# A change to a kernel

A Trainium2 kernel in raw Bass. Each change is traced through the code before it is run; then its result is given, and at the end why.

## The inputs

From the reference program:

~~~python
D_MODEL = 1024
BATCH = 1
SEQ = 128
DEPTH = 2
DEC_BATCH = 1
DEC_SEQ = 256
PAST_LEN = 128
GRID_W = 64
D_CONV = D_MODEL // 4
D_HYENA = D_MODEL // 4
D_ATTN = D_MODEL - D_CONV - D_HYENA
DIFF_DK = 64
N_HEADS = D_ATTN // (2 * DIFF_DK)
DIFF_DV = 2 * DIFF_DK
IN_COLS = 2 * D_CONV + 3 * D_HYENA + 3 * D_ATTN
CONV_WIDTH = 31
SHORT_WIDTH = 3
HYENA_ORDER = 2
HYENA_EMB = 17
HYENA_BANDS = (HYENA_EMB - 1) // 2
HYENA_HIDDEN = 64
HYENA_MIN_DECAY = math.log(1e-2) / 1.5
HYENA_MAX_DECAY = math.log(1e-2) / 0.3
N_EXPERTS = 64
TOP_K = 8
N_GROUPS = 8
TOPK_GROUPS = 4
GROUP_SCORE_TOP = 2
D_EXPERT = 256
D_SHARED = 256
ROUTED_SCALE = 2.5
EXPERT_BLOCK = 128
Q_BLOCK = 128
ROPE_BASE = 10000.0
EPS = 1e-6
N_MOD = 6
kernel_name = 'diff_hymba_flow_step'
~~~

The reference program's inputs, by name, type and shape:

~~~text
x_prompt: float32 [1, 128, 1024]
x_sample: float32 [1, 256, 1024]
cache_k: float32 [1, 2, 4, 128, 128]
cache_v: float32 [1, 2, 4, 128, 128]
c: float32 [1, 1024]
c_ctx: float32 [1024]
w_mod: float32 [2, 1024, 6144]
b_mod: float32 [2, 6144]
g_pre_mix: float32 [2, 1024]
g_post_mix: float32 [2, 1024]
g_pre_ffn: float32 [2, 1024]
g_post_ffn: float32 [2, 1024]
w_in: float32 [2, 1024, 2816]
w_out: float32 [2, 1024, 1024]
conv_w: float32 [2, 31, 256]
conv_b: float32 [2, 256]
conv_ln_g: float32 [2, 256]
conv_ln_b: float32 [2, 256]
hy_short_w: float32 [2, 3, 768]
hy_short_b: float32 [2, 768]
hy_w1: float32 [2, 17, 64]
hy_b1: float32 [2, 64]
hy_w2: float32 [2, 64, 64]
hy_b2: float32 [2, 64]
hy_freq: float32 [2, 64]
hy_w3: float32 [2, 64, 1024]
hy_bias: float32 [2, 2, 256]
lam_q1: float32 [2, 64]
lam_k1: float32 [2, 64]
lam_q2: float32 [2, 64]
lam_k2: float32 [2, 64]
subln_g: float32 [2, 128]
router_w: float32 [2, 1024, 64]
router_b: float32 [2, 64]
exp_w_gate: float32 [2, 64, 1024, 256]
exp_w_up: float32 [2, 64, 1024, 256]
exp_w_down: float32 [2, 64, 256, 1024]
sh_w_gate: float32 [2, 1024, 256]
sh_w_up: float32 [2, 1024, 256]
sh_w_down: float32 [2, 256, 1024]
~~~

## The kernel

This version passes the check below. Parts that the changes do not touch are left out, as marked.

~~~python
import math
from contextlib import ExitStack
import concourse.bass as bass
from concourse import mybir
F32 = mybir.dt.float32
F32R = mybir.dt.float32r
ALU = mybir.AluOpType
ACT = mybir.ActivationFunctionType
AX = mybir.AxisListType.X
P = 128
DM = 1024
KD = DM // P
DEPTH = 2
NT = 3
TOK = NT * P
# ... lines 16 to 23 left out
NE = 64
DE = 256
# ... lines 26 to 31 left out
NPC = 6
BIG = 1.0e30
REPL = -3.0e38
# ... lines 35 to 63 left out
    def do(self, ins, sem):
        self.sig(ins, sem)
        self.wait(sem)
def build(nc, I, O):
    lam_init = [0.8 - 0.6 * math.exp(-0.3 * l) for l in range(DEPTH)]
    with ExitStack() as ctx:
        def sb(name, shape, dt=F32, c=ctx):
            return c.enter_context(nc.sbuf_tensor(name, shape, dt))
        X = sb("X", [P, NT, DM])
        with ExitStack() as ht:
            HT = sb("HT", [P, KD, TOK], c=ht)
        YH = sb("YH", [P, DM], F32R)
        YL = sb("YL", [P, DM], F32R)
        SCAT = sb("SCAT", [P, 2, TOK], F32R)
        sb("unused", [P, KD * TOK - 2 * DM - 2 * TOK])
        RING = sb("RING", [P, SLOTS * CHW])
        GROW = sb("GROW", [P, 2, DM])
# ... lines 81 to 88 left out
        SCR = sb("SCR", [P, 1088])
        RSM = sb("RSM", [P, 200])
        NRD = sb("NRD", [P, 1], mybir.dt.int32)
        IDX = sb("IDX", [P, 2], mybir.dt.int32)
        h_rows = nc.dram_tensor("h_rows", [TOK, DM], F32, kind="Internal").ap()
        PASSED = sb("PASSED", [1, 32])
        with ExitStack() as mx:
# ... lines 96 to 102 left out
            KS = sb("KS", [P, NT, 2, 2, 256], c=mx)
            QT = sb("QT", [P, NH, TOK], c=mx)
            KT = sb("KT", [P, NH, 512], c=mx)
            VC = sb("VC", [P, NH, P], c=mx)
# ... lines 107 to 113 stand in the diff
            WDH = sb("WDH", [P, 2, 2, 512], F32R, c=me)
            WDL = sb("WDL", [P, 2, 2, 512], F32R, c=me)
            EH = sb("EH", [P, 2, KD, P], F32R, c=me)
            EL = sb("EL", [P, 2, KD, P], F32R, c=me)
            AH = sb("AH", [P, 2, P], F32R, c=me)
            AL = sb("AL", [P, 2, P], F32R, c=me)
            SEL_ = sb("SELT", [P, NT, P], F32R, c=me)
            RHE = sb("RHE", [P, NT, 4], F32R, c=me)
            RH = sb("RH", [P, NT, NE, 2], F32R, c=me)
        RS3 = SCR[:, 0:192].rearrange("p (t e) -> p t e", t=NT)
        SEL = SCR[:, 192:384].rearrange("p (t e) -> p t e", t=NT)
        MAX8 = SCR[:, 384:576].rearrange("p (t g e) -> p t g e", t=NT, g=8)
        WTOK = SCR[:, 576:768].rearrange("p (t e) -> p t e", t=NT)
        SELM = SCR[:, 768:960].rearrange("p (t e) -> p t e", t=NT)
        MSK = SCR[:, 960:1024]
        REP = SCR[:, 1024:1088]
        GSC = RSM[:, 0:24].rearrange("p (t g) -> p t g", t=NT)
        CM1 = RSM[:, 24:88].rearrange("p (i j) -> p i j", i=8)
        CM2 = RSM[:, 88:152].rearrange("p (i j) -> p i j", i=8)
        RNK, PEN, TOP = RSM[:, 152:160], RSM[:, 160:168], RSM[:, 168:176]
        SUM = RSM[:, 176:178]
# ... lines 135 to 142 stand in the diff
            return CST[0:rows, a:b]
        def par(name, rows=P):
            a, b = PAR[name]
            return PR[0:rows, a:b]
        ident = cst("ident")
# ... lines 148 to 171 left out
        def piece(q, b):
            if q < 4:
                ks = slice(2 * q, 2 * q + 2)
# ... lines 175 to 185 left out
        class Mix:
            def __init__(self, l):
# ... lines 188 to 191 left out
                self.pe_piece = sem(f"pe_piece_{l}")
# ... lines 193 to 221 left out
                self.a_y = sem(f"a_y_{l}")
                self.y_ready = sem(f"y_ready_{l}")
                self.sc_done = sem(f"sc_done_{l}")
        mixes = [Mix(l) for l in range(DEPTH)]
        (pe_hid, pe_filt, pe_spec, mod_used, mod_half, pe_mod, pe_grow, pe_hT, pe_u, pe_ztr, pe_zspec, pe_conv, pe_ln, pe_qk,
         pe_S, pe_PT, pe_O, pe_OT, pe_y, pe_rt, pe_tk, pe_pos) = map(sem, (
# ... lines 228 to 234 left out
        (d_cond, d_fr, d_arg, d_filt, d_mod, d_ms, d_xn, d_hT, d_u, d_cv, d_sc, d_rope, d_ln, d_zs, d_gate,
         d_max, d_P, d_oms, d_on, d_yms, d_x, d_rt, d_tk, d_pos, d_res, d_lam) = map(sem, (
# ... lines 237 to 240 left out
        K_FILT, K_MOD, K_AU, K_DU, K_CV, K_SC, K_ROPE, K_LN, K_ZS, K_GATE, K_P, K_RT, K_POS = (
# ... lines 242 to 254 left out
        def _(sp):
# ... lines 256 to 281 left out
            def routed(m, l, e, b, before):
                sp.wait_ge(m.w_split, (NPC - 1) * before)
                sp.wait_ge(m.w_split4, before)
# ... lines 285 to 288 left out
            for l in range(DEPTH):
# ... lines 290 to 308 left out
                for t in range(NT):
                    sp.wait_ge(a_tk, 3 * l + t + 1)
                    sp.wait_ge(d_tk, 3 * l + t + 1)
                    sp.dma_start(h_rows[t * P:(t + 1) * P], HTOK[:, t, :]).then_inc(m.h_out, 16)
                routed(m, l, 1, 0, 1)
                sp.wait_ge(d_pos, K_POS * (l + 1))
# ... lines 315 to 317 left out
                with sp.Fori(0, NE // 2 - 1) as i:
                    routed(m, l, 2 * i + 2, 1, 2 * i + 2)
                    routed(m, l, 2 * i + 3, 0, 2 * i + 3)
                with sp.If(rounds > 1):
                    with sp.Fori(1, rounds) as r:
                        with sp.Fori(0, NE // 2) as i:
                            routed(m, l, 2 * i, 1, r * NE + 2 * i)
                            routed(m, l, 2 * i + 1, 0, r * NE + (2 * i + 1))
                sp.wait_ge(m.w_split, rounds * (NE * (NPC - 1)) + (NPC - 1))
                sp.wait_ge(m.w_split4, rounds * NE + 1)
# ... lines 328 to 336 left out
        def _(pool):
# ... lines 338 to 342 left out
            def mixture_pool(l):
# ... lines 344 to 349 left out
                def split(E, b):
                    after(m.w_round, NPC * E + (NPC + 5))
                    src, high, low = piece(4, b)
                    nc.gpsimd.tensor_tensor(low, src, high.bitcast(F32), ALU.subtract).then_inc(m.w_split4, 1)
                def select(E, e, free=True):
# ... lines 355 to 360 left out
                    for t in range(NT):
                        nc.gpsimd.tensor_scalar(SEL_[:, t, :], cst("iota")[:, 0:P], PCOL[:, t:t + 1], None,
                                                ALU.is_equal).then_inc(m.p_sel, 1)
# ... lines 364 to 369 left out
                def step(E, e, b, prev=True, nxt=True, nxt2=True):
                    if nxt2:
                        select(E + 2, e + 2)
                    if prev:
                        after(m.sc_done, E - 1)
                    after(m.d_list, E + 1)
                    nc.gpsimd.tensor_scalar(SCAT[:, b, :], cst("iota"), LST[:, b, 3:4], None, ALU.is_equal).then_inc(m.p_scat, 1)
                    if nxt2:
                        gather(E + 2, b)
# ... lines 379 to 386 stand in the diff
                    gather(E0, 0, free=not first)
                    select(E0 + 1, 1)
                    gather(E0 + 1, 1, free=not first)
                    split(E0, 1)
                    step(E0, 0, 0, prev=False)
                    step(E0 + 1, 1, 1, prev=False)
                    with pool.Fori(1, NE // 2 - 1) as i:
                        step(2 * i + E0, 2 * i, 0)
                        step(2 * i + (E0 + 1), 2 * i + 1, 1)
# ... lines 396 to 401 stand in the diff
                with pool.If(rounds > 1):
                    with pool.Fori(1, rounds) as r:
                        nc.gpsimd.tensor_scalar(POS, POS, -float(P), None, ALU.add).then_inc(m.p_shift, 1)
                        after(m.p_shift, r)
                        a_round(NE * r, False)
# ... lines 407 to 419 left out
        def _(pe):
# ... lines 421 to 427 left out
            def mod_chunk(l, i):
# ... lines 429 to 433 left out
                sec, part = divmod(i, 2)
                for hf in range(2):
                    if part == 0 and sec > 0:
                        pe.wait_ge(a_mod, 12 * l + 2 * sec - 1 + hf)
                    for c in range(4):
                        mm = nc.tensor.matmul(PS[hf][0:2, :], COND[:, 4 * part + c, :], w[:, c, hf * 512:(hf + 1) * 512],
                                              start=(part == 0 and c == 0), stop=(part == 1 and c == 3))
                    if hf == 0:
                        if part == 1:
                            mm.then_inc(mod_half, 1)
                mm.then_inc(mod_used, 1)
                if part == 0 and sec > 0:
                    mod_columns(l, sec - 1)
            def spectra(l, q):
# ... lines 448 to 451 left out
                for part, f in ((0, FA), (1, FB)):
                    if q == 0:
                        w = cst("cf1" if part == 0 else "sf1")
                        mm = nc.tensor.matmul(PS[b + part][:, :], w, f[:, 0, :], start=True, stop=True)
                    else:
                        w = cst("cf2" if part == 0 else "sf2").rearrange("p (t f) -> p t f", t=2)
                        for t in range(2):
                            mm = nc.tensor.matmul(PS[b + part][:, :], w[:, t, (q - 1) * P:q * P], f[:, 1 + t, :],
                                                  start=(t == 0), stop=(t == 1))
                mm.then_inc(pe_spec, 1)
            def gate_rows(l, r):
                for cond in range(2):
                    if cond == 1:
                        pe.wait_ge(a_grow, 4 * (2 * l + r) + 2)
                    for k in range(KD):
                        mm = nc.tensor.matmul(PS[6 + k // 4][:, (k % 4) * P:(k % 4 + 1) * P],
                                              GC[:, r, k, cond:cond + 1].to_broadcast([P, P]), ident,
# ... lines 469 to 502 left out
            def split_down(m, E, hf):
                if hf == 0:
                    pe.wait_ge(m.w_split4, E + 2)
                else:
                    pe.wait_ge(m.w_split, (NPC - 1) * E + 2 * (NPC - 1))
            def mixture_pe(l):
                m = mixes[l]
                for t in range(NT):
                    pe.wait_ge(m.sh_el, t + 1)
                    if t == 0:
                        pe.wait_ge(a_rt, l + 1)
                    for q in range(4):
# ... lines 515 to 530 stand in the diff
                    mm.then_inc(m.sh_at, 1)
                    pe.wait_ge(m.sh_al, t + 1)
                    if t == 0:
                        pe.wait_ge(a_tk, 3 * (l + 1))
                        pe.wait_ge(d_tk, 3 * (l + 1))
                    for hf in range(2):
# ... lines 537 to 542 stand in the diff
                        pe.wait_ge(m.rows_in[b], n)
                    else:
                        pe.wait_ge(m.a_eh, 2 * E + 1)
                        pe.wait_ge(m.d_el, 2 * E + 1)
                    for c in range(4):
                        k = 4 * h + c
                        mm = nc.tensor.transpose(PS[7][:, c * P:(c + 1) * P], XG[:, b, k * P:(k + 1) * P], ident)
                    mm.then_inc(m.pe_rows, 1)
                def lists(E):
                    pe.wait_ge(m.p_sel, NT * E + NT)
# ... lines 553 to 569 stand in the diff
                        pe.wait_ge(m.w_split, (NPC - 1) * E + (NPC + q))
                        if q == 0 or (q == 2 and not nxt):
                            pe.wait_ge(m.a_eh, 2 * E + (q // 2 + 1))
                            pe.wait_ge(m.d_el, 2 * E + (q // 2 + 1))
# ... lines 574 to 588 stand in the diff
                    else:
                        pe.wait_ge(m.y_ready, 2 * E)
                    if nxt2:
                        lists(E + 2)
                    pe.wait_ge(m.d_act, E + 1)
                    for j in range(2):
# ... lines 595 to 601 stand in the diff
                            pe.wait_ge(m.d_al, E + 1)
# ... lines 603 to 608 stand in the diff
                    lists(E0 + 1)
                    pe.wait_ge(m.d_list, E0 + 2)
                    rows(E0, 0, 0, 16 * half + 16)
                    rows(E0, 1, 0, None)
                    step(E0, 0, 16 * half + 16, prev=False)
                    step(E0 + 1, 1, 16 * half + 32)
                    with pe.Fori(1, NE // 2 - 1) as i:
                        step(2 * i + E0, 0, 16 * i + (16 * half + 16))
# ... lines 617 to 623 stand in the diff
                        a_round(NE * r, NE // 2 * r)
            for l in range(DEPTH):
                pe.wait_ge(const_in, 32)
                pe.wait_ge(par_in, 16 * (l + 1))
# ... lines 628 to 635 left out
                for t in range(NT):
# ... lines 637 to 639 left out
                    for half in range(2):
                        mm = nc.tensor.matmul(PS[b + half][:, :], HID[:, 4, t * P:(t + 1) * P],
                                              par("w3", 64)[:, half * 512:(half + 1) * 512], start=True, stop=True)
# ... lines 643 to 656 left out
                for n in range(10):
# ... lines 658 to 661 left out
                    w = RING[:, (i % SLOTS) * CHW + (n % 4) * DM:(i % SLOTS) * CHW + (n % 4 + 1) * DM].rearrange(
# ... lines 663 to 679 left out
                for c in range(2):
                    mm = nc.tensor.matmul(PS[6][:, 0:TOK], cst("mean"), CN[:, c, :], start=(c == 0), stop=(c == 1))
# ... lines 682 to 694 left out
                    mm = nc.tensor.matmul(PS[6][:, 0:TOK], cst("mean"), SG[:, c, :], start=(c == 0), stop=(c == 1))
# ... lines 696 to 804 left out
        def _(act):
            own = Own(act)
            sc = nc.scalar
            def grow(l, r):
                g = GROW[:, :, :].rearrange("t c (q k) -> t c k q", k=KD)
                for cond in range(2):
                    act.wait_ge(pe_grow, 2 * (2 * l + r) + cond + 1)
                    for b in range(2):
                        own.sig(sc.activation(g[:, cond, 4 * b:4 * b + 4, :],
                                              PS[6 + b][:, :].rearrange("t (k q) -> t k q", k=4), ACT.Copy), a_grow)
            def squares(l, r):
                if l + r > 0:
                    act.wait_ge(d_x, 6 * l + 3 * r)
                for t in range(NT):
                    own.wait(a_ss)
                    own.sig(sc.activation(SCR[:, 0:DM], X[:, t, :], ACT.Square, accum_out=ST[:, t:t + 1]), a_ss)
            def features(l, r):
                for k in range(KD):
                    act.wait_ge(pe_hT, 8 * (2 * l + r) + k + 1)
                    own.sig(sc.activation(HT[:, k, 0:P], PS[4 + k % 2][:, 0:P], ACT.Identity,
                                          bias=MODC[:, 3 * r, k, 0:1], scale=ASC[:, r, k, 0:1]), a_hT)
            def y_squares(l, r, ready):
                for t in range(NT):
                    for hf in range(2):
                        ready(t, hf)
                        own.sig(sc.activation(SCR[:, 0:512], PS[2 * t + hf][:, :], ACT.Square,
                                              accum_out=ST[:, 6 + 2 * t + hf:7 + 2 * t + hf]), a_yss)
                        own.wait(a_yss)
            def mixture_act(l):
# ... lines 834 to 836 left out
                def rnd(q, b):
                    src, high, _ = piece(q, b)
                    sc.activation(high, src, ACT.Copy).then_inc(m.w_round, 1)
                def tokens(t):
                    if t == 2:
                        act.wait_ge(m.sh_gu, 1)
                    sc.activation(EH[:, t % 2, :, :], HT[:, :, t * P:(t + 1) * P], ACT.Copy).then_inc(m.sh_eh, 1)
# ... lines 844 to 848 left out
                for n in range(6):
                    if n % 2 == 0:
                        act.wait_ge(pe_tk, 6 * l + n + 1)
                        own.sig(sc.activation(HTOK[:, n // 2, 0:512], PS[n][:, :], ACT.Copy), a_tk)
                    if n < 4:
                        rnd(2 + n, 0)
# ... lines 855 to 863 stand in the diff
                        tokens(2)
                    act.wait_ge(m.sh_at, t + 1)
# ... lines 866 to 871 stand in the diff
                    sc.activation(EH[:, b, 4 * h:4 * h + 4, :].rearrange("p k s -> p (k s)"), PS[7][:, :],
                                  ACT.Copy).then_inc(m.a_eh, 1)
                def step(E, b, raw_n, prev=True, nxt=True):
# ... lines 875 to 895 stand in the diff
                    raws(1, 48 * half + 48)
                    for q in range(NPC):
                        rnd(q, 1)
# ... lines 899 to 905 stand in the diff
                    step(E0 + (NE - 2), 0, 48 * half + (48 * (NE // 2 - 1) + 96))
                    step(E0 + (NE - 1), 1, None, nxt=False)
                    act.wait_ge(m.sc_done, E0 + NE)
                act.wait_ge(m.sh_dn, NT)
                a_round(0, 0)
                with act.If(rounds > 1):
                    with act.Fori(1, rounds) as r:
                        a_round(NE * r, NE // 2 * r)
            act.wait_ge(const_in, 32)
            own.sig(sc.activation(COND[:, :, :].rearrange("p k c -> p (k c)"), cst("cond"), ACT.Sigmoid), a_cond)
            for l in range(DEPTH):
                act.wait_ge(par_in, 16 * (l + 1))
                squares(l, 0)
                for n in range(2):
                    act.wait_ge(d_arg, 8 * l + 4 * (n + 1))
                    own.sig(sc.activation(HID[:, 3 + n, :], HID[:, 2, :], ACT.Sin, scale=2 * math.pi), a_hid)
                act.wait_ge(d_fr, 5 * (l + 1))
                own.sig(sc.activation(ST[:, 34:36], ST[:, 32:34], ACT.Exp), a_lam)
                def mod_rows(sec):
                    for hf in range(2):
# ... lines 926 to 929 left out
                        sc.activation(MROW[:, sec % 2, hf * 512:(hf + 1) * 512], PS[hf][0:2, :], ACT.Copy).then_inc(a_mod, 1)
                mod_rows(0)
                mod_rows(1)
                for q in range(NT):
                    act.wait_ge(pe_spec, NT * l + q + 1)
                    for part in range(2):
                        own.sig(sc.activation(KS[:, q, part, :, :].rearrange("p o n -> p (o n)"),
                                              PS[2 + 2 * (q % 2) + part][:, :], ACT.Copy), a_spec)
# ... lines 938 to 945 left out
                for n in range(19):
# ... lines 947 to 949 left out
                    if n < 4:
                        own.sig(sc.activation(SG[:, n // 2, :], PS[n % 6][:, 0:TOK], ACT.Sigmoid), a_u)
                    elif n < 10:
                        own.sig(sc.activation(RW[:, n - 4, 1:1 + P], PS[n % 6][:, 0:P], ACT.Copy), a_u)
                        own.sig(sc.activation(RW[:, n - 4, 2 + P:2 + P + 256], PS[n % 6][:, P:TOK], ACT.Copy), a_u)
                    else:
                        c, t = divmod(n - 10, 3)
                        if n == 10:
                            act.wait_ge(pe_spec, NT * (l + 1))
                        own.sig(sc.activation(QKV[:, t, 512 * c:512 * (c + 1)], PS[n % 6][:, :], ACT.Copy), a_u)
                for h in range(NH):
                    act.wait_ge(pe_qk, 8 * l + 2 * h + 1)
                    own.sig(sc.activation(QT[:, h, :], PS[(2 * h) % 4][:, 0:TOK], ACT.Copy), a_qk)
                    act.wait_ge(pe_qk, 8 * l + 2 * h + 2)
                    own.sig(sc.activation(KT[:, h, 0:P], PS[(2 * h + 1) % 4][:, 0:P], ACT.Copy), a_qk)
                    own.sig(sc.activation(KT[:, h, 2 * P:4 * P], PS[(2 * h + 1) % 4][:, P:TOK], ACT.Copy), a_qk)
# ... lines 966 to 978 left out
                for i in range(NUN + 2):
                    if i < NUN:
# ... lines 981 to 985 left out
                        for c in range(2):
                            own.sig(sc.activation(EX[:, i % 2, c, 0:kn * P], PS[2 * (i % 2) + c][:, 0:kn * P], ACT.Exp,
                                                  bias=ST[:, 46 + 2 * (i % 2) + c:47 + 2 * (i % 2) + c], scale=DK ** -0.5,
                                                  accum_out=ST[:, 50 + 2 * (i % 2) + c:51 + 2 * (i % 2) + c]), a_exp)
                    if 1 <= i <= NUN:
# ... lines 991 to 993 left out
                        own.sig(sc.activation(PT[:, u % 2, 0:kn * P], PS[4][:, 0:kn * P], ACT.Copy), a_PT)
                        act.wait_ge(pe_O, NUN * l + u + 1)
                        own.wait(a_oss)
                        own.sig(sc.activation(SCR[:, 0:P], PS[5][:, 0:P], ACT.Square,
                                              accum_out=ST[:, 56 + u % 2:57 + u % 2]), a_oss)
                    if i >= 2:
# ... lines 1000 to 1002 left out
                        own.sig(sc.activation(YT[:, 4 + h, t * P:(t + 1) * P], PS[6][:, 0:P], ACT.Identity,
                                              scale=ST[:, 38:39]), a_OT)
                own.wait(a_oss)
                def y_ready(t, hf):
                    act.wait_ge(pe_y, 6 * l + 3 * hf + t + 1)
                y_squares(l, 0, y_ready)
# ... lines 1009 to 1012 left out
                own.sig(sc.activation(RS3, PS[6][:, 0:NT * NE].rearrange("p (t e) -> p t e", t=NT), ACT.Sigmoid), a_rt)
# ... lines 1014 to 1019 left out
        def _(dve):
# ... lines 1021 to 1023 left out
            def normalise(l, r):
                dve.wait_ge(a_ss, 3 * (2 * l + r + 1))
                do(v.tensor_scalar(ST[:, 3:6], ST[:, 0:3], 1.0 / DM, EPS, ALU.mult, ALU.add), d_ms)
# ... lines 1027 to 1029 left out
            def features(l, r):
                for k in range(KD):
                    dve.wait_ge(pe_hT, 8 * (2 * l + r) + k + 1)
                    sig(v.tensor_scalar(HT[:, k, P:TOK], PS[k % 4][:, P:TOK], ASC[:, r, k, 1:2], MODC[:, 3 * r, k, 1:2],
                                        ALU.mult, ALU.add), d_hT)
            def residual(l, r):
                dve.wait_ge(a_yss, 12 * l + 6 * (r + 1))
                s = ST[:, 6:12].rearrange("p (t h) -> p t h", h=2)
                do(v.tensor_tensor(ST[:, 18:21], s[:, :, 0], s[:, :, 1], ALU.add), d_yms)
                do(v.tensor_scalar(ST[:, 12:15], ST[:, 18:21], 1.0 / DM, EPS, ALU.mult, ALU.add), d_yms)
                dve.wait_ge(p_pow, K_POW * l + POW[f"y{r}"])
                dve.wait_ge(a_grow, 4 * (2 * l + r + 1))
                for t in range(NT):
                    c = 0 if t == 0 else 1
                    for hf in range(2):
                        cols = slice(hf * 512, (hf + 1) * 512)
                        do(v.scalar_tensor_tensor(out=SCR[:, cols], in0=PS[2 * t + hf][:, :], scalar=ST[:, 15 + t:16 + t],
# ... lines 1047 to 1080 stand in the diff
                    do(v.tensor_copy(RH[:, c, :, 0], w), d_pos)
                    do(v.tensor_tensor(RH[:, c, :, 1], w, RH[:, c, :, 0].bitcast(F32), ALU.subtract), d_pos)
                    do(v.tensor_copy(RHE[:, c, 2:3], cst("tokid")[:, c:c + 1]), d_pos)
                    do(v.tensor_scalar(RHE[:, c, 3:4], cst("tokid")[:, c:c + 1], 0.0, None, ALU.mult), d_pos)
                dve.wait_ge(pe_pos, l + 1)
                before = PS[7][:, 0:NT * NE].rearrange("p (t e) -> p t e", t=NT)
                do(v.scalar_tensor_tensor(out=POS, in0=before, scalar=256.0, in1=SELM, op0=ALU.mult, op1=ALU.mult), d_pos)
                do(v.tensor_tensor(POS, POS, SELM, ALU.add), d_pos)
                do(v.tensor_scalar(POS, POS, -1.0, None, ALU.add), d_pos)
                do(v.tensor_reduce(RSM[:, 190:191], PS[7][:, NT * NE:(NT + 1) * NE], AX, ALU.max), d_pos)
                do(v.tensor_scalar(RSM[:, 191:192], RSM[:, 190:191], P / 256.0, 1.0, ALU.is_gt, ALU.add), d_pos)
                do(v.tensor_scalar(RSM[:, 192:193], RSM[:, 190:191], 2 * P / 256.0, RSM[:, 191:192], ALU.is_gt, ALU.add), d_pos)
                do(v.tensor_copy(NRD[:, :], RSM[:, 192:193]), d_pos)
            def mixture_dve(l):
                m = mixes[l]
                def split(n, q, b):
                    dve.wait_ge(m.w_round, n)
                    src, high, low = piece(q, b)
                    v.tensor_tensor(low, src, high.bitcast(F32), ALU.subtract).then_inc(m.w_split, 1)
                def tokens(t):
                    dve.wait_ge(m.sh_eh, t + 1)
                    v.tensor_tensor(EL[:, t % 2, :, :], HT[:, :, t * P:(t + 1) * P], EH[:, t % 2, :, :].bitcast(F32),
                                    ALU.subtract).then_inc(m.sh_el, 1)
                dve.wait_ge(kv_out, 32 * (l + 1))
                tokens(0)
                split(1, 0, 0)
                split(2, 1, 0)
                for t in range(NT):
                    dve.wait_ge(pe_tk, 6 * l + 2 * t + 2)
                    sig(v.tensor_copy(HTOK[:, t, 512:1024], PS[2 * t + 1][:, :]), d_tk)
# ... lines 1111 to 1119 stand in the diff
                    v.tensor_tensor(ACTV, PS[6][:, DE:2 * DE], ACTV, ALU.mult).then_inc(m.sh_act, 1)
                    if t == 0:
                        tokens(2)
# ... lines 1123 to 1128 stand in the diff
                    high, low = [x[:, b, 4 * h:4 * h + 4, :].rearrange("p k s -> p (k s)") for x in (EH, EL)]
                    v.tensor_tensor(low, PS[7][:, :], high.bitcast(F32), ALU.subtract).then_inc(m.d_el, 1)
                def lst(E, b, old=True):
                    dve.wait_ge(m.pe_list, E + 1)
# ... lines 1133 to 1135 left out
                    dve.wait_ge(m.d_lcp, E + 1)
                    v.tensor_tensor(LST[:, b, 0:1], LST[:, b, 1:2], LST[:, b, 2:3], ALU.add).then_inc(m.d_lw, 1)
                    v.tensor_copy(IDX[:, b:b + 1], LST[:, b, 3:4]).then_inc(m.d_list, 1)
                def step(E, b, nxt=True, nxt2=True):
# ... lines 1140 to 1148 stand in the diff
                    dve.wait_ge(m.d_lw, E + 1)
                    dve.wait_ge(m.a_sig, E + 1)
                    v.scalar_tensor_tensor(out=ACTV, in0=PS[6][:, 0:DE], scalar=LST[:, b, 0:1], in1=SGM,
                                           op0=ALU.mult, op1=ALU.mult).then_inc(m.d_a1, 1)
                    dve.wait_ge(m.d_a1, E + 1)
                    v.tensor_tensor(ACTV, PS[6][:, DE:2 * DE], ACTV, ALU.mult).then_inc(m.d_act, 1)
                    nsplit(2)
                    dve.wait_ge(m.a_h, E + 1)
                    v.tensor_tensor(AL[:, :, :].rearrange("p j s -> p (j s)"), PS[7][:, 0:DE],
                                    AH[:, :, :].rearrange("p j s -> p (j s)").bitcast(F32), ALU.subtract).then_inc(m.d_al, 1)
                    if nxt2:
                        lst(E + 2, b)
# ... lines 1161 to 1168 stand in the diff
                        lst(E0 + e, e, old=not first)
                    for q in (0, 1, 2, 3, 5):
                        split(NPC * E0 + (NPC + q + 1), q, 1)
                    for h in range(2):
                        rows(E0, h, 0)
                    step(E0, 0)
                    step(E0 + 1, 1)
                    with dve.Fori(1, NE // 2 - 1) as i:
                        step(2 * i + E0, 0)
                        step(2 * i + (E0 + 1), 1)
                    step(E0 + (NE - 2), 0, nxt2=False)
                    step(E0 + (NE - 1), 1, nxt=False, nxt2=False)
                    dve.wait_ge(m.sc_done, E0 + NE)
                a_round(0, True)
                with dve.If(rounds > 1):
                    with dve.Fori(1, rounds) as r:
                        a_round(NE * r, False)
            dve.wait_ge(const_in, 32)
            dve.wait_ge(a_cond, 1)
            do(v.tensor_tensor(COND[:, :, :].rearrange("p k c -> p (k c)"), COND[:, :, :].rearrange("p k c -> p (k c)"),
                               cst("cond"), ALU.mult), d_cond)
            for l in range(DEPTH):
# ... lines 1191 to 1196 left out
                do(v.tensor_reduce(ST[:, 32:34], FW[:, 0:P].rearrange("p (a b) -> p a b", a=2), AX, ALU.add), d_fr)
                for n in range(2):
# ... lines 1199 to 1201 left out
                    do(v.tensor_scalar(HID[:, 0, :], PS[7][0:64, 0:TOK], FRS[:, 0:1], FRS[:, 1 + n:2 + n], ALU.mult, ALU.add), d_arg)
                    do(v.tensor_scalar(HID[:, 1, :], HID[:, 0, :], MAGIC, -MAGIC, ALU.add, ALU.add), d_arg)
                    do(v.tensor_tensor(HID[:, 2, :], HID[:, 0, :], HID[:, 1, :], ALU.subtract), d_arg)
                    do(v.tensor_scalar(HID[:, 2, :], HID[:, 2, :], 0.4999999, -0.4999999, ALU.min, ALU.max), d_arg)
                dve.wait_ge(a_lam, l + 1)
                do(v.tensor_scalar(ST[:, 36:37], ST[:, 34:35], ST[:, 35:36], lam_init[l], ALU.subtract, ALU.add), d_lam)
                win = cst("win").rearrange("p (t n) -> p t n", t=NT)
                win0 = cst("win0").rearrange("p (t n) -> p t n", t=NT)
                two = lambda ap: ap.rearrange("p (o n) -> p o n", o=2)
                for t in range(NT):
                    dve.wait_ge(pe_filt, NT * l + t + 1)
                    b = 2 + 2 * (t % 2)
                    sig(v.tensor_tensor(two(FW), two(PS[b][:, :]), win[:, t, :].unsqueeze(1).to_broadcast([P, 2, 256]), ALU.mult), d_filt)
                    do(v.tensor_tensor(two(BW), two(PS[b + 1][:, :]), win0[:, t, :].unsqueeze(1).to_broadcast([P, 2, 256]), ALU.mult), d_filt)
                    sig(v.tensor_tensor(FA[:, t, :], FW, BW, ALU.add), d_filt)
                    do(v.tensor_tensor(FB[:, t, :], FW, BW, ALU.subtract), d_filt)
                normalise(l, 0)
                dve.wait_ge(pe_mod, l + 1)
                do(v.tensor_tensor(MODC[:, :, :, :].rearrange("p s k c -> p (s k) c"),
                                   PS[6][:, 0:96].rearrange("p (s c) -> p s c", c=2),
                                   par("bmod").unsqueeze(2).to_broadcast([P, 48, 2]), ALU.add), d_mod)
                for r in range(2):
                    gpre = par(f"gpre{r + 1}").unsqueeze(2).to_broadcast([P, KD, 2])
                    gpost = par(f"gpost{r + 1}").unsqueeze(2).to_broadcast([P, KD, 2])
                    do(v.tensor_scalar(ASC[:, r, :, :], MODC[:, 3 * r + 1, :, :], 1.0, None, ALU.add), d_mod)
# ... lines 1227 to 1260 left out
                                sig(v.tensor_scalar(dst, src, sw[:, c, 0:1], par("sb")[:, c:c + 1], ALU.mult, ALU.add), d_sc)
# ... lines 1262 to 1456 left out
~~~

## The check

Each version is built for the chip and then run in the instruction-level simulator with its race detector on. The run must end, and the outputs must be finite and agree with the reference within bounds. A version can fail by a data race, a semaphore race, a deadlock, NaN or inf, wrong values, a read of memory that it has not written, or a refusal by the build. The simulator fills memory that was never written with NaN and refuses most reads of bytes that still belong to an earlier tile. The race detector takes semaphore waits and drains, with what follows from them, as order. Queue order serves between TensorE's matmuls and transposes, except in the row-tile case below; on another engine it does not order a compute instruction's write after an earlier compute instruction's read, whatever the distance. It also counts as data races, when nothing orders them, two engines on one PSUM bank and 32-partition quadrant, reads included; two matmuls from different row tiles of one tiling mode into one bank and quadrant; and two Pool instructions in which different Q7 cores both read or both write the same 16 partitions, the cores being counted from each operand's start partition. A wait on an engine's compute instruction covers its earlier compute instructions. Most reads of SBUF or PSUM bytes last written under another tensor's name are refused, padding included.

## Change 1, to the kernel above

~~~diff
--- before.py
+++ after.py
@@ -107,7 +107,13 @@
             YS = sb("YS", [P, NT, 2, 256], c=mx)
             ON = sb("ON", [P, 2, P], c=mx)
         with ExitStack() as me:
-            HTOK = sb("HTOK", [P, NT, DM], c=me)
+            with ExitStack() as hs:
+                HTOK = sb("HTOK", [P, NT, DM], c=hs)
+            YH1 = sb("YH1", [P, DM], F32R, c=me)
+            YL1 = sb("YL1", [P, DM], F32R, c=me)
+            sb("unused1", [P, (NT - 2) * DM], c=me)
+            ACTV = sb("ACTV", [P, DE], c=me)[:, :]
+            SGM = sb("SGM", [P, DE], c=me)[:, :]
             XG = sb("XG", [P, 2, DM], c=me)
             WGH = sb("WGH", [P, KD, 512], F32R, c=me)
             WGL = sb("WGL", [P, KD, 512], F32R, c=me)
@@ -135,8 +141,7 @@
         LST = RSM[:, 180:188].rearrange("p (b c) -> p b c", b=2)
         PCOL = RSM[:, 194:197]
         POS = RS3
-        ACTV = SCR[:, 192:448]
-        SGM = SCR[:, 448:704]
+        YHb, YLb = (YH, YH1), (YL, YL1)
         PS = [ctx.enter_context(nc.psum_tensor(f"PS{i}", [P, 512], F32)) for i in range(8)]
         def cst(name, rows=P):
             a, b = CONST[name]
@@ -379,8 +384,6 @@
                     if nxt:
                         split(E + 1, b)
                 def a_round(E0, first):
-                    if first:
-                        split(E0 - 1, 0)
                     select(E0, 0, free=not first)
                     if first:
                         pool.wait_ge(m.h_out, 16 * NT)
@@ -396,6 +399,7 @@
                     step(E0 + (NE - 2), NE - 2, 0, nxt2=False)
                     step(E0 + (NE - 1), NE - 1, 1, nxt=False, nxt2=False)
                     after(m.sc_done, E0 + NE)
+                split(-1, 0)
                 pool.wait_ge(d_pos, K_POS * (l + 1))
                 rounds = pool.value_load(NRD[0:1, 0:1], min_val=1, max_val=NT)
                 a_round(0, True)
@@ -515,16 +519,6 @@
                         pe.wait_ge(m.w_split, q + 1)
                         mm = gate_up(m, q, t % 2)
                     mm.then_inc(m.sh_gu, 1)
-                    if t == 0:
-                        pe.wait_ge(d_rt, K_RT * (l + 1))
-                        for a in range(NT + 1):
-                            n = min(a + 1, NT)
-                            for c in range(n):
-                                w = cst("before") if c == a else cst("mean")
-                                mm = nc.tensor.matmul(PS[7][:, a * NE:(a + 1) * NE], w, SELM[:, c, :],
-                                                      start=(c == 0), stop=(c == n - 1))
-                        mm.then_inc(pe_pos, 1)
-                        pe.wait_ge(d_pos, K_POS * (l + 1))
                     pe.wait_ge(m.sh_act, t + 1)
                     for j in range(2):
                         mm = nc.tensor.transpose(PS[7][:, j * P:(j + 1) * P], ACTV.rearrange("p (q j) -> p j q", j=2)[:, j, :], ident)
@@ -537,6 +531,15 @@
                         split_down(m, -1, hf)
                         mm = down(hf, PS[2 * t + hf][:, :])
                     mm.then_inc(m.sh_dn, 1)
+                pe.wait_ge(d_rt, K_RT * (l + 1))
+                for a in range(NT + 1):
+                    n = min(a + 1, NT)
+                    for c in range(n):
+                        w = cst("before") if c == a else cst("mean")
+                        mm = nc.tensor.matmul(PS[7][:, a * NE:(a + 1) * NE], w, SELM[:, c, :],
+                                              start=(c == 0), stop=(c == n - 1))
+                mm.then_inc(pe_pos, 1)
+                pe.wait_ge(d_pos, K_POS * (l + 1))
                 rounds = pe.value_load(NRD[0:1, 0:1], min_val=1, max_val=NT)
                 def rows(E, h, b, n):
                     if h == 0:
@@ -553,17 +556,17 @@
                     for t in range(NT):
                         mm = nc.tensor.matmul(PS[7][:, 256:260], SEL_[:, t, :], RHE[:, t, :], start=(t == 0), stop=(t == NT - 1))
                     mm.then_inc(m.pe_list, 1)
-                def scatter(E, b, tiles):
-                    if 0 in tiles:
+                def scatter(E, b, parts):
+                    if 0 in parts:
                         pe.wait_ge(m.y_ready, 2 * E + 2)
                         pe.wait_ge(m.p_scat, E + 1)
-                    for t in tiles:
-                        for hf in range(2):
-                            cols = slice(hf * 512, (hf + 1) * 512)
-                            w = SCAT[:, b, t * P:(t + 1) * P]
-                            nc.tensor.matmul(PS[2 * t + hf][:, :], w, YH[:, cols], start=False, stop=False, skip_group_check=True)
-                            mm = nc.tensor.matmul(PS[2 * t + hf][:, :], w, YL[:, cols], start=False, stop=True, skip_group_check=True)
-                    if NT - 1 in tiles:
+                    for part in parts:
+                        t, hf = divmod(part, 2)
+                        cols = slice(hf * 512, (hf + 1) * 512)
+                        w = SCAT[:, b, t * P:(t + 1) * P]
+                        nc.tensor.matmul(PS[part][:, :], w, YHb[b][:, cols], start=False, stop=False, skip_group_check=True)
+                        mm = nc.tensor.matmul(PS[part][:, :], w, YLb[b][:, cols], start=False, stop=True, skip_group_check=True)
+                    if 5 in parts:
                         mm.then_inc(m.sc_done, 1)
                 def step(E, b, n, prev=True, nxt=True, nxt2=True):
                     for q in range(4):
@@ -574,15 +577,15 @@
                         if q == 0 and prev:
                             pe.wait_ge(m.y_ready, 2 * E - 1)
                         gate_up(m, q, b).then_inc(m.pe_piece, 1)
-                        if q == 0 and nxt:
+                        if q == 1 and nxt:
                             pe.wait_ge(m.a_eh, 2 * E + 2)
                             pe.wait_ge(m.d_el, 2 * E + 2)
                             if prev:
                                 pe.wait_ge(m.y_ready, 2 * E)
-                        if q in (0, 2) and nxt:
-                            rows(E + 1, q // 2, 1 - b, n)
+                        if q in (1, 2) and nxt:
+                            rows(E + 1, q - 1, 1 - b, n)
                     if prev:
-                        scatter(E - 1, 1 - b, (0, 1))
+                        scatter(E - 1, 1 - b, (0, 1, 2))
                     if nxt:
                         pe.wait_ge(m.a_eh, 2 * E + 4)
                         pe.wait_ge(m.d_el, 2 * E + 4)
@@ -595,7 +598,7 @@
                         mm = nc.tensor.transpose(PS[7][:, j * P:(j + 1) * P], ACTV.rearrange("p (q j) -> p j q", j=2)[:, j, :], ident)
                     mm.then_inc(m.pe_at, 1)
                     if prev:
-                        scatter(E - 1, 1 - b, (2,))
+                        scatter(E - 1, 1 - b, (3, 4))
                     for hf in range(2):
                         split_down(m, E, hf)
                         if hf == 0:
@@ -603,6 +606,8 @@
                         if hf == 1 and nxt2:
                             pe.wait_ge(m.d_list, E + 3)
                         down(hf, PS[6 + hf][:, :]).then_inc(m.pe_piece, 1)
+                    if prev:
+                        scatter(E - 1, 1 - b, (5,))
                 def a_round(E0, half):
                     lists(E0)
                     pe.wait_ge(m.d_list, E0 + 1)
@@ -617,7 +622,7 @@
                         step(2 * i + (E0 + 1), 1, 16 * i + (16 * half + 32))
                     step(E0 + (NE - 2), 0, 16 * half + 8 * NE, nxt2=False)
                     step(E0 + (NE - 1), 1, None, nxt=False, nxt2=False)
-                    scatter(E0 + (NE - 1), 1, (0, 1, 2))
+                    scatter(E0 + (NE - 1), 1, range(6))
                 a_round(0, 0)
                 with pe.If(rounds > 1):
                     with pe.Fori(1, rounds) as r:
@@ -855,9 +860,7 @@
                 tokens(1)
                 for t in range(NT):
                     act.wait_ge(m.sh_gu, t + 1)
-                    if t == 0:
-                        act.wait_ge(d_pos, K_POS * (l + 1))
-                    else:
+                    if t > 0:
                         act.wait_ge(m.sh_a1, t)
                     sc.activation(SGM, PS[6][:, 0:DE], ACT.Sigmoid).then_inc(m.sh_sig, 1)
                     if t == 0:
@@ -866,6 +869,7 @@
                     if t > 0:
                         act.wait_ge(m.sh_dn, t)
                     sc.activation(AH[:, :, :].rearrange("p j s -> p (j s)"), PS[7][:, 0:DE], ACT.Copy).then_inc(m.sh_ah, 1)
+                act.wait_ge(d_pos, K_POS * (l + 1))
                 rounds = act.value_load(NRD[0:1, 0:1], min_val=1, max_val=NT)
                 def rows(E, h, b):
                     act.wait_ge(m.pe_rows, 2 * E + (h + 1))
@@ -875,21 +879,23 @@
                     for q in range(4):
                         if nxt and q == 0:
                             raws(b, raw_n)
-                        if q in (0, 3) and nxt:
-                            rows(E + 1, q // 3, 1 - b)
-                        if q == 3 or nxt:
-                            act.wait_ge(m.pe_piece, NPC * E + (q + 1))
                         if q == 3:
+                            if nxt:
+                                rows(E + 1, 1, 1 - b)
+                            act.wait_ge(m.pe_piece, NPC * E + 4)
                             sc.activation(SGM, PS[6][:, 0:DE], ACT.Sigmoid).then_inc(m.a_sig, 1)
                         if nxt:
+                            if q == 1:
+                                rows(E + 1, 0, 1 - b)
+                            act.wait_ge(m.pe_piece, NPC * E + (q + 1))
                             rnd(q, b)
                     act.wait_ge(m.pe_at, E + 1)
                     sc.activation(AH[:, :, :].rearrange("p j s -> p (j s)"), PS[7][:, 0:DE], ACT.Copy).then_inc(m.a_h, 1)
                     for hf in range(2):
                         act.wait_ge(m.pe_piece, NPC * E + (5 + hf))
                         if hf == 0 and prev:
-                            act.wait_ge(m.sc_done, E)
-                        sc.activation(YH[:, hf * 512:(hf + 1) * 512], PS[6 + hf][:, :], ACT.Copy).then_inc(m.a_y, 1)
+                            act.wait_ge(m.sc_done, E - 1)
+                        sc.activation(YHb[b][:, hf * 512:(hf + 1) * 512], PS[6 + hf][:, :], ACT.Copy).then_inc(m.a_y, 1)
                         if nxt:
                             rnd(4 + hf, b)
                 def a_round(E0, half):
@@ -899,7 +905,7 @@
                     for h in range(2):
                         rows(E0, h, 0)
                     step(E0, 0, 48 * half + 96, prev=False)
-                    step(E0 + 1, 1, 48 * half + 96)
+                    step(E0 + 1, 1, 48 * half + 96, prev=False)
                     with act.Fori(1, NE // 2 - 1) as i:
                         step(2 * i + E0, 0, 48 * i + (48 * half + 96))
                         step(2 * i + (E0 + 1), 1, 48 * i + (48 * half + 96))
@@ -1047,34 +1053,34 @@
                                                   in1=GROW[:, c, cols], op0=ALU.mult, op1=ALU.mult), d_res)
                         ins = v.tensor_tensor(X[:, t, cols], X[:, t, cols], SCR[:, cols], ALU.add)
                         do(ins, d_x if hf == 1 else d_res)
-            def route():
+            def scores():
                 do(v.tensor_tensor(SEL, RS3, par("rb").unsqueeze(1).to_broadcast([P, NT, NE]), ALU.add), d_rt)
                 for t in range(NT):
                     for g in range(8):
                         sig(v.max(MAX8[:, t, g, :], SEL[:, t, 8 * g:8 * g + 8]), d_rt)
                 own.wait(d_rt)
                 do(v.tensor_tensor(GSC, MAX8[:, :, :, 0], MAX8[:, :, :, 1], ALU.add), d_rt)
-                for t in range(NT):
-                    gj = GSC[:, t, :].unsqueeze(1).to_broadcast([P, 8, 8])
-                    gi = GSC[:, t, :].unsqueeze(2).to_broadcast([P, 8, 8])
-                    do(v.tensor_tensor(CM1, gj, gi, ALU.is_gt), d_rt)
-                    do(v.tensor_tensor(CM2, gj, gi, ALU.is_equal), d_rt)
-                    do(v.tensor_tensor(CM2, CM2, cst("tri").rearrange("p (i j) -> p i j", i=8), ALU.mult), d_rt)
-                    do(v.tensor_tensor(CM1, CM1, CM2, ALU.add), d_rt)
-                    do(v.tensor_reduce(RNK, CM1, AX, ALU.add), d_rt)
-                    do(v.tensor_scalar(RNK, RNK, 4.0, None, ALU.is_lt), d_rt)
-                    do(v.tensor_scalar(PEN, RNK, BIG, -BIG, ALU.mult, ALU.add), d_rt)
-                    msk = MSK.rearrange("p (g e) -> p g e", g=8)
-                    sel = SEL[:, t, :].rearrange("p (g e) -> p g e", g=8)
-                    do(v.tensor_tensor(msk, sel, RNK.unsqueeze(2).to_broadcast([P, 8, 8]), ALU.mult), d_rt)
-                    do(v.tensor_tensor(msk, msk, PEN.unsqueeze(2).to_broadcast([P, 8, 8]), ALU.add), d_rt)
-                    do(v.max(TOP, MSK), d_rt)
-                    do(v.match_replace(REP, TOP, MSK, REPL), d_rt)
-                    do(v.tensor_scalar(SELM[:, t, :], REP, REPL, None, ALU.is_equal), d_rt)
-                    do(v.tensor_tensor(WTOK[:, t, :], RS3[:, t, :], SELM[:, t, :], ALU.mult), d_rt)
-                    do(v.tensor_reduce(SUM[:, 0:1], WTOK[:, t, :], AX, ALU.add), d_rt)
-                    do(v.reciprocal(SUM[:, 1:2], SUM[:, 0:1]), d_rt)
-                    do(v.tensor_scalar(WTOK[:, t, :], WTOK[:, t, :], SUM[:, 1:2], 2.5, ALU.mult, ALU.mult), d_rt)
+            def route(t):
+                gj = GSC[:, t, :].unsqueeze(1).to_broadcast([P, 8, 8])
+                gi = GSC[:, t, :].unsqueeze(2).to_broadcast([P, 8, 8])
+                do(v.tensor_tensor(CM1, gj, gi, ALU.is_gt), d_rt)
+                do(v.tensor_tensor(CM2, gj, gi, ALU.is_equal), d_rt)
+                do(v.tensor_tensor(CM2, CM2, cst("tri").rearrange("p (i j) -> p i j", i=8), ALU.mult), d_rt)
+                do(v.tensor_tensor(CM1, CM1, CM2, ALU.add), d_rt)
+                do(v.tensor_reduce(RNK, CM1, AX, ALU.add), d_rt)
+                do(v.tensor_scalar(RNK, RNK, 4.0, None, ALU.is_lt), d_rt)
+                do(v.tensor_scalar(PEN, RNK, BIG, -BIG, ALU.mult, ALU.add), d_rt)
+                msk = MSK.rearrange("p (g e) -> p g e", g=8)
+                sel = SEL[:, t, :].rearrange("p (g e) -> p g e", g=8)
+                do(v.tensor_tensor(msk, sel, RNK.unsqueeze(2).to_broadcast([P, 8, 8]), ALU.mult), d_rt)
+                do(v.tensor_tensor(msk, msk, PEN.unsqueeze(2).to_broadcast([P, 8, 8]), ALU.add), d_rt)
+                do(v.max(TOP, MSK), d_rt)
+                do(v.match_replace(REP, TOP, MSK, REPL), d_rt)
+                do(v.tensor_scalar(SELM[:, t, :], REP, REPL, None, ALU.is_equal), d_rt)
+                do(v.tensor_tensor(WTOK[:, t, :], RS3[:, t, :], SELM[:, t, :], ALU.mult), d_rt)
+                do(v.tensor_reduce(SUM[:, 0:1], WTOK[:, t, :], AX, ALU.add), d_rt)
+                do(v.reciprocal(SUM[:, 1:2], SUM[:, 0:1]), d_rt)
+                do(v.tensor_scalar(WTOK[:, t, :], WTOK[:, t, :], SUM[:, 1:2], 2.5, ALU.mult, ALU.mult), d_rt)
             def slots(l):
                 for c in range(NT):
                     w = WTOK[:, c, :]
@@ -1111,9 +1117,9 @@
                     split(3 + t + t // 2, 2 + t + t // 2, 0)
                 tokens(1)
                 dve.wait_ge(a_rt, l + 1)
-                route()
-                slots(l)
+                scores()
                 for t in range(NT):
+                    route(t)
                     dve.wait_ge(m.sh_sig, t + 1)
                     v.tensor_tensor(ACTV, PS[6][:, 0:DE], SGM, ALU.mult).then_inc(m.sh_a1, 1)
                     dve.wait_ge(m.sh_a1, t + 1)
@@ -1123,6 +1129,7 @@
                     dve.wait_ge(m.sh_ah, t + 1)
                     v.tensor_tensor(AL[:, :, :].rearrange("p j s -> p (j s)"), PS[7][:, 0:DE],
                                     AH[:, :, :].rearrange("p j s -> p (j s)").bitcast(F32), ALU.subtract).then_inc(m.sh_al, 1)
+                slots(l)
                 rounds = dve.value_load(NRD[0:1, 0:1], min_val=1, max_val=NT)
                 def rows(E, h, b):
                     dve.wait_ge(m.a_eh, 2 * E + (h + 1))
@@ -1140,9 +1147,9 @@
                     def nsplit(q):
                         if nxt:
                             split(NPC * E + (2 * NPC + q + 1), q, b)
+                    nsplit(0)
                     if nxt:
                         rows(E + 1, 0, 1 - b)
-                    nsplit(0)
                     nsplit(1)
                     if nxt:
                         rows(E + 1, 1, 1 - b)
@@ -1161,8 +1168,8 @@
                     nsplit(3)
                     for hf in range(2):
                         dve.wait_ge(m.a_y, 2 * E + (hf + 1))
-                        v.tensor_tensor(YL[:, hf * 512:(hf + 1) * 512], PS[6 + hf][:, :],
-                                        YH[:, hf * 512:(hf + 1) * 512].bitcast(F32), ALU.subtract).then_inc(m.y_ready, 1)
+                        v.tensor_tensor(YLb[b][:, hf * 512:(hf + 1) * 512], PS[6 + hf][:, :],
+                                        YHb[b][:, hf * 512:(hf + 1) * 512].bitcast(F32), ALU.subtract).then_inc(m.y_ready, 1)
                     nsplit(5)
                 def a_round(E0, first):
                     for e in range(2):
~~~

### Trace

1. Hunks in order.
- Allocation: `HTOK` goes into an inner scope that closes; `YH1`, `YL1`, `unused1` reuse its columns; `ACTV`, `SGM` become tensors.
- `YHb, YLb` pair the buffers.
- Pool: `split(-1, 0)` runs before the `d_pos` wait.
- PE: the position matmuls (PS[7], `pe_pos`) move after the shared loop.
- PE: `scatter` takes parts 0..5; `rows` move to q=1,2; part 5 follows `down`.
- Act: the `d_pos` wait moves; rows/rnd order changes; the `sc_done` bound becomes E-1; step E0+1 has `prev=False`.
- DVE: `route` splits into `scores` and `route(t)`; `slots` moves; `nsplit(0)` precedes rows; YL is per parity.

2. Space. HTOK is 3*1024 = 3072 words; YH1 + YL1 + unused1 are 1024 each, 3072. ACTV and SGM add 512 words (2 KiB per partition) to `me`. The `mx` list is partly left out, so no total can be formed; growth is small.

3. Does YH1 overwrite HTOK while the h_rows DMA reads it? The first YH1 write is Act at E=1, after `pe_piece`. PE got there through `rows_in`, which follows Pool's gather, which follows `pool.wait_ge(m.h_out, 16 * NT)`. YL1 follows `a_y`. In the other direction, layer 1 writes HTOK after layer 0's scatter: Act and DVE both wait `sc_done` E0+NE. Each name is written before its reads: HTOK halves by Act and DVE, YH1 and YL1 as 512-column halves before `y_ready`. `unused1` is never read.

4. ACTV and SGM lay in SCR 192:704, over SEL, MAX8 and part of WTOK (576:768). That is what Act's old t=0 `d_pos` wait protected. Now they are separate, so routing for t=1,2 can still read SEL and WTOK. Are the new bytes free of mixer readers? Act writes SGM after `sh_gu` 1, which needs `sh_el` 1, which DVE gives after `dve.wait_ge(kv_out, 32 * (l + 1))`. ACTV is written by DVE itself after that wait.

5. Can the shared phase still finish? PE t=0 waits `a_rt`, runs gate_up and signals `sh_gu` 1. Act writes SGM, `sh_sig` 1. DVE finishes `scores`, `route(0)`, then meets `sh_sig` 1 and gives `sh_act` 1. PE transposes; AH, AL; then down waits `split_down(m, -1, 0)`: `w_split4` >= 1. That comes only from Pool's `split(-1, 0)`. If it stayed behind `d_pos`, which now follows the shared phase, the cycle would lock; it is now ahead, waiting `w_round` -6+11 = 5. Act reaches that at n=2 of its HTOK loop. The lock does not form.

6. Is the earlier Pool write into piece(4,0) low safe against mixer reads? Compute reads end before the residual that feeds `pe_hT` and `pe_tk`, and Act's fifth rounding follows `pe_tk`. The kv_out DMA reads are ordered only if Act or Pool waits for them, in lines which are left out. Act already writes the high pieces in that phase without `d_pos`, so a guard there is plausible but unseen. This stays an open point.

7. Position matmuls. PS[7] at t=2 was read by Act (AH) and DVE (AL); PE passed `sh_al` 3 before down, so the bank is free. `d_rt` still gets the same increments: 1+24+1+3*18 = 80. PE waits K_RT; DVE in `slots` waits `pe_pos` l+1; PE then waits `d_pos`. DVE's earlier loop needs only PE work already issued. Act, with its wait now ahead of `value_load`, reads NRD after the copy. PE, Pool and SP keep theirs, and DVE runs `slots` itself with `do` waits.

8. Shared reuse. SGM at t=1: Act waits `sh_a1` 1. PS[6] at t=1: PE has passed `sh_act` 1. ACTV at t=1: DVE passed `sh_ah` 1, which follows the transposes.

9. PE step E. Gate q uses k-tiles 2q and 2q+1, so q=2 needs half 1 of EH/EL. After q=1's gate PE waits `a_eh` and `d_el` 2E+2, which also frees PS[7] from rows(E,1); in the last step the `q == 2 and not nxt` wait serves. rows(E+1,0) at q=1 also waits `y_ready` 2E with prev, so hf=1 of E-1 has been read from PS[7]. rows(E+1,1) at q=2 waits 2E+3. At E0, prev is False, and PS[7]'s earlier list reads end at `d_list` E0+2.

10. Cycle across the engines in step E? Act: rnd(0) needs `pe_piece` 6E+1; rows(E+1,0) needs `pe_rows` 2E+3, issued after PE q=1; rnd(1), rnd(2) need 6E+2, 6E+3; rows(E+1,1) needs 2E+4, issued after q=2, and PE for it needs `a_eh` 2E+3, already given. DVE: nsplit(0) needs `w_round` 6E+13, the rnd(0) ahead of rows; then rows 0, nsplit(1), rows 1. Act issues no wait on DVE here, and PE's `d_el` 2E+3 follows nsplit(0). It runs through. With nxt False, Act goes only to q=3 and waits 6E+4.

11. Scatter. Part p gives t=p//2, hf=p%2, PS[p], and the SCAT slice of t. Step E passes parity 1-b for E-1, matching `YHb[b]` written at E-1. Parts (0,1,2), (3,4), (5) cover six; the tail uses `range(6)`. `sc_done` rises once, on part 5. Part 0 waits `y_ready` 2E, which covers both halves for later parts. These matmuls touch PS[0..5]; Act and DVE meanwhile use PS[6] and PS[7].

12. Buffer reuse. Act at E writes `YHb[b]`, last read by scatter(E-2), after which `sc_done` is E-1: exactly the bound. E=2 waits 1, given in PE step 1 after scatter(0). E=63 waits 62, from scatter(61). E0 and E0+1 skip it: a later round starts after Act's `sc_done` E0+NE. DVE's YL write follows `a_y`, so it inherits that order. Could Act lock? For E it needs scatter(E-2), which PE ends in step E-1, before `pe_piece` 6E+5. Pool's SCAT bound was already E-1.

13. PS[6] at step E+1 q=0: PE waits `y_ready` 2E+1, so hf=0 has been read, although part 5 now sits between. Part 5 waits for nothing new. Residual reads of PS[0..5] follow the final `sc_done`.

14. Operand legality. YH1 and YL1 have the dtype and shape of YH and YL; ACTV and SGM are fp32 SBUF tensors with full partitions. The position groups use `start` on disjoint columns of PS[7] one after another; the Trainium skill's PSUM page says `first_mm` clears bits, not data, so closed groups keep their sums.

15. Weighing: no printed line shows a failure. The riskiest new access is the YH1/YL1 pair over HTOK and its reuse two experts later, closed by the `h_out` wait and `sc_done` E-1. The residual risks are Pool's earlier split against the KV output DMA, if unguarded in left-out lines, and the space total. The forecast is a pass.

Verdict before the run: it passes the check (chance of passing: 80 in 100).

### Result

The version passed the check.

## Why change 1 passed

A near version read memory that it had not written, or went out of bounds:

~~~text
RuntimeError: Attempt to read data for sbuf tensor NRD (id: 24) accessed memory that's uninitialized
~~~

From that version to this one:

~~~diff
--- before.py
+++ after.py
@@ -870,4 +870,5 @@
                         act.wait_ge(m.sh_dn, t)
                     sc.activation(AH[:, :, :].rearrange("p j s -> p (j s)"), PS[7][:, 0:DE], ACT.Copy).then_inc(m.sh_ah, 1)
+                act.wait_ge(d_pos, K_POS * (l + 1))
                 rounds = act.value_load(NRD[0:1, 0:1], min_val=1, max_val=NT)
                 def rows(E, h, b):
~~~

The change moves `slots(l)` behind the shared-expert loop on DVE, and `slots` ends with `do(v.tensor_copy(NRD[:, :], RSM[:, 192:193]), d_pos)`, the write of the round count. Act used to wait for it at t == 0, by `act.wait_ge(d_pos, K_POS * (l + 1))`. That wait had to leave the t == 0 branch: `slots` now needs the loop finished, and the loop needs Act.

The kept line is the same wait, placed just before `rounds = act.value_load(NRD[0:1, 0:1], min_val=1, max_val=NT)`. Act's other waits there are weaker. Its last AH copy waits for `sh_at` 3 and `sh_dn` 2, and neither implies that DVE has begun `slots`.

The near version lacks only this line. Its run stopped on "sbuf tensor NRD (id: 24) accessed memory that's uninitialized". The message names no engine, but the reader is Act's `value_load`: it is the only one stripped of its wait, and restoring that one line ends the fault. The first layer has no earlier NRD value, so unwritten bytes are read.

The rule comes from the code and the message: a register load from SBUF needs a wait or an explicit drain that orders it after the write. On a chip the read would return whatever NRD holds, possibly a wrong round count (not run).

The trace in hindsight. The forecast was right. Step 7 decided it: it placed Act's `d_pos` wait ahead of `value_load`, with NRD read "after the copy", which is the line that the near version lacks. Step 15 ranked YH1/YL1 as riskiest instead.

Step 7 is false in one count: "1+24+1+3*18 = 80". `route(t)` has 16 signalled instructions, so the total is 1+24+1+48 = 74. Its claim that the change leaves the number of increments alone still holds.

Step 6 rested on left-out lines, and step 2 could form no space total. The pass settles both for the build and the simulator: no race on the earlier Pool split, and the tensors fit.

To carry over. When the producer of a value read by `value_load` is moved later, check on each engine that loads it that a wait on the producing write still stands before the load.
